# A change to a kernel

A Trainium2 kernel in Tile for eight cores. Each change is traced through the code before it is run; then its result is given, and at the end why.

## The inputs

From the reference program:

~~~python
D_MODEL = 1024
BATCH = 1
SEQ = 256
DEPTH = 1
MEM_LEN = 256
MOBA_HEADS = 8
MOBA_HEAD_DIM = 64
MOBA_BLOCK = 256
MOBA_TOPK = 3
MOBA_Q_CHUNK = 32
RET_HEADS = 4
RET_QK_DIM = 128
RET_V_DIM = 128
RET_CHUNK = 128
ROPE_BASE = 10000.0
MEM_HEADS = 4
MEM_HEAD_DIM = 128
REL_BUCKETS = 32
REL_MAX_DIST = 2048
D_FF = 2816
CONV_WIDTH = 3
EPS = 1e-6
NEG_INF = -1e30
MOBA_W = MOBA_HEADS * MOBA_HEAD_DIM
RET_QK_W = RET_HEADS * RET_QK_DIM
RET_V_W = RET_HEADS * RET_V_DIM
MEM_W = MEM_HEADS * MEM_HEAD_DIM
IN_SIZES = (MOBA_W, MOBA_W, MOBA_W, RET_QK_W, RET_QK_W, RET_V_W, RET_V_W, MEM_W, D_MODEL, D_MODEL, D_MODEL)
IN_SPLIT_AT = tuple(int(s) for s in np.cumsum(IN_SIZES)[:-1])
D_IN = int(sum(IN_SIZES))
kernel_name = "hybrid_moba_retention_memory_block"
_drawn_inputs = setup_float32
def setup_float32(seed: int = 0) -> dict:
    key = jax.random.key(0)
    ks = jax.random.split(key, 18)
    f32 = jnp.float32
    L = DEPTH
    def dense(k, shape, fan_in):
        return jax.random.normal(k, shape, f32) * fan_in ** -0.5
    def gain(k, shape):
        return 1.0 + 0.02 * jax.random.normal(k, shape, f32)
    return {
        "x": jax.random.normal(ks[0], (BATCH, SEQ, D_MODEL), f32),
        "mem": jax.random.normal(ks[1], (BATCH, MEM_LEN, D_MODEL), f32),
        "g_mix": gain(ks[2], (L, D_MODEL)),
        "w_in": dense(ks[3], (L, D_MODEL, D_IN), D_MODEL),
        "rel_bias": 0.5 * jax.random.normal(ks[4], (REL_BUCKETS, MOBA_HEADS), f32),
        "ret_gn_gain": gain(ks[5], (L, RET_V_W)),
        "g_mem": gain(ks[6], (L, D_MODEL)),
        "w_mem_kv": dense(ks[7], (L, D_MODEL, 2 * MEM_W), D_MODEL),
        "w_br_attn": dense(ks[8], (L, MOBA_W, D_MODEL), MOBA_W),
        "w_br_ret": dense(ks[9], (L, RET_V_W, D_MODEL), RET_V_W),
        "w_br_mem": dense(ks[10], (L, MEM_W, D_MODEL), MEM_W),
        "w_out": dense(ks[11], (L, D_MODEL, D_MODEL), D_MODEL),
        "g_ffn": gain(ks[12], (L, D_MODEL)),
        "w_up": dense(ks[13], (L, D_MODEL, 2 * D_FF), D_MODEL),
        "conv_w": dense(ks[14], (L, CONV_WIDTH, 2 * D_FF), CONV_WIDTH),
        "conv_b": 0.02 * jax.random.normal(ks[15], (L, 2 * D_FF), f32),
        "w_down": dense(ks[16], (L, D_FF, D_MODEL), D_FF),
        "g_final": gain(ks[17], (D_MODEL,)),
    }
def setup_float32(seed=0):
    import zlib
    import numpy as np
    out = dict(_drawn_inputs(seed))
    spreads = {}
    factors = {'g_mix': 3.677,
     'ret_gn_gain': 7.899,
     'g_mem': 8.0,
     'g_ffn': 13.132,
     'conv_b': 12.597,
     'g_final': 8.229,
     'rel_bias': 2.822}
    for name, (base, spread) in spreads.items():
        noise = np.random.default_rng([zlib.crc32(name.encode()), seed]).standard_normal(out[name].shape)
        drawn = base * np.exp(spread * noise) if base else spread * noise
        out[name] = jnp.asarray(drawn.astype(out[name].dtype))
    for name, factor in factors.items():
        out[name] = (out[name] * factor).astype(out[name].dtype)
    return out
def setup_inputs():
    return {k: jnp.asarray(v).astype(jnp.bfloat16) for k, v in setup_float32(0).items()}
~~~

## The kernel

This version passes the check below. Lines that stand in the diff are not repeated here, as marked.

~~~python
import math
import numpy as np
import ml_dtypes
import concourse.bass as bass
from concourse import mybir
BF = mybir.dt.bfloat16
F32 = mybir.dt.float32
AF = mybir.ActivationFunctionType
OP = mybir.AluOpType
AX = mybir.AxisListType
EPS = 1e-6
GROUP = [list(range(8))]
def input_shard_spec():
    r8 = ("core_a", "core_b", "hbm")
    return {
        "rel_bias": (None, r8),
        "w_br_attn": (None, None, r8),
        "w_br_ret": (None, None, r8),
        "w_br_mem": (None, None, r8),
        "w_out": (None, None, r8),
        "g_ffn": (None, r8),
        "w_down": (None, None, r8),
        "g_final": (r8,),
    }
def _bf(a):
    return np.ascontiguousarray(np.asarray(a, np.float32).astype(ml_dtypes.bfloat16))
def _constants():
    ident = np.eye(128, dtype=np.float32)
    half = 64
    inv = 10000.0 ** (-np.arange(half, dtype=np.float32) / half)
    ang = np.arange(256, dtype=np.float32)[:, None] * inv[None, :]
    cos, sin = np.cos(ang).T, np.sin(ang).T
    cos = np.concatenate([cos, cos], 0)
    sin = np.concatenate([sin, -sin], 0)
    rot = np.concatenate([cos, sin], 1)
    lg = np.log1p(-np.power(2.0, -5.0 - np.arange(4, dtype=np.float32)))
    j = np.arange(128)[:, None]
    i = np.arange(256)[None, :]
    dec = np.zeros((4, 128, 384), np.float32)
    for h in range(4):
        d0 = np.where(i >= j, np.exp(lg[h] * np.maximum(i - j, 0)), 0.0)
        d1 = np.where(i[:, :128] >= j, np.exp(lg[h] * np.maximum(i[:, :128] - j, 0)), 0.0)
        dec[h] = np.concatenate([d0, d1], 1) * (128 ** -0.5)
    onehot = np.zeros((33, 512), np.float32)
    for jj in range(511):
        d = jj - 255
        if d < 0:
            onehot[32, jj] = -1e30
            continue
        if d < 16:
            b = d
        else:
            b = 16 + int(np.float32(np.log(np.float32(d) / np.float32(16))) / np.float32(math.log(128.0)) * np.float32(16))
            b = min(b, 31)
        onehot[b, jj] = 1.0
    onehot[32, 511] = -1e30
    ident = np.concatenate([ident, ident[::-1]], 1)
    return _bf(ident), _bf(rot), _bf(dec), _bf(onehot)
def kernel(tc, ins, outs):
    nc = tc.nc
    out = outs[0]
    ident_np, rot_np, dec_np, onehot_np = _constants()
    ident_d = nc.inline_tensor(ident_np, "c_ident")
    rot_d = nc.inline_tensor(rot_np, "c_rot")
    dec_d = nc.inline_tensor(dec_np, "c_dec")
    onehot_d = nc.inline_tensor(onehot_np, "c_onehot")
    SYNC = mybir.DependencyInfo(mybir.DependencyClass.Sync, mybir.DependencyReason.DATA)
    def after(one, first):
        tc.add_manual_dep(one.ins, first.ins.name, SYNC)
    pid = nc.partition_id()
    is_ret = pid < 4
    role = pid // 4
    head = pid % 4
    w_in = ins["w_in"][0]
# ... lines 75 to 81 stand in the diff
        psm = st.enter_context(tc.psum_pool(name="psm", bufs=6))
        def T(shape, dt, name, pool=cp):
            return pool.tile(shape, dt, name=name)
        def PT(name):
            return pst.tile([128, 1024], BF, name=name, tag="tp")
        def PM(name):
            return psm.tile([128, 512], F32, name=name, tag="mm")
        relx = T([33, 1], BF, "relx")
        nc.vector.memset(relx[:], 1.0)
        warm = T([128, 128], BF, "warm")
        nc.vector.memset(warm[:], 0.0)
# ... lines 93 to 108 stand in the diff
            kw = {} if cond is None else dict(cond=cond)
            return nc.sync.dma_start(out=dst, in_=src, **kw)
        def pk(w):
            return w.rearrange("(p k) c -> p k c", k=8)
        wa = T([128, 8, 3, 64], BF, "wa")
        for s in range(3):
            wload(wa[:, :, s, :], pk(w_in[:, bass.ds(pid * 64 + 512 * s, 64)]))
        HALF = [slice(0, 128), slice(128, 256)]
        ya_all = T([128, 4, 256], BF, "ya_all")
        yr_all = T([128, 8, 256], BF, "yr_all")
        mg_all = [T([128, 8, 128], BF, f"mg_all{m}") for m in range(2)]
        h_all = [T([128, 8, 128], BF, f"h_all{m}") for m in range(2)]
        ss_all = [T([8, 128], F32, f"ss_all{m}") for m in range(2)]
        a_all = [[T([128, n, 128], BF, f"a_all{m}{i}") for i, n in enumerate((8, 8, 6))] for m in range(2)]
        f_all = [T([128, 8, 132], BF, f"f_all{m}") for m in range(2)]
        cc = st.enter_context(
            tc.collective(
                replica_groups=GROUP,
                shared_outs=[t[:] for t in (ya_all, yr_all, *mg_all, *h_all, *ss_all, *a_all[0], *a_all[1], *f_all)],
                sems=16,
            )
        )
        sems = list(cc.sems)
        def send(dst, src, pat, **sizes):
            s = sems.pop(0)
            inc = cc.remote_dma_broadcast_einops(dst, src, remote_sem=s, repeat=pat, sizes=sizes or None)
# ... lines 135 to 144 stand in the diff
            out=toep[:],
            in_=bass.AP(tensor=b0.tensor, offset=b0.offset + 128, ap=[list(b0.ap[0]), [1, 128], [1, 256]]),
        )
        m_sb = [T([128, 1024], BF, f"m{m}") for m in range(2)]
        m0_load = wload(m_sb[0][:], ins["mem"][0, 0:128, :], role)
        after(m0_load, brow_done)
        wload(m_sb[1][:], ins["mem"][0, 128:256, :], role)
        wload(gm[:, 1, :], ins["g_mem"][0].rearrange("(p k) -> p k", k=8))
        wq = T([128, 8, 128], BF, "wq")
        wload(wq[:], pk(w_in[:, bass.ds(pid * 128 + role * 1536 + 1536, 128)]))
        wkr = T([128, 8, 128], BF, "wkr")
        wvr = T([128, 8, 128], BF, "wvr")
        wgr = T([128, 8, 128], BF, "wgr")
        wkm = T([128, 8, 128], BF, "wkm")
# ... lines 159 to 197 stand in the diff
        def row_bcast(ps, col, nm):
# ... lines 199 to 217 stand in the diff
                            ident,
# ... lines 219 to 244 stand in the diff
        nc.vector.tensor_tensor(kT[:], qk[64:128, 0:256], xbc[64:128, :], OP.mult)
        va = T([128, 2, 64], BF, "va")
        vps = PM("vps")
        for m in range(2):
# ... lines 249 to 255 stand in the diff
                nc.vector.tensor_scalar(mx[:], mx[:], scale, None, OP.mult)
# ... lines 257 to 395 stand in the diff
        def uload(s, kk):
            return wload(
                wu[:, kk * 4 : kk * 4 + 4, s, :],
# ... lines 399 to 411 stand in the diff
        for m in range(2):
            pb = PM("pb")
            for h in range(4):
                nc.tensor.matmul(pb[:, 0:128], lhsT=wba[:, h, :], rhs=ya_all[:, h, HALF[m]], start=(h == 0), stop=(h == 3))
            for b in range(2):
                for r in range(4):
                    nc.tensor.matmul(
                        pb[:, b * 128 + 128 : b * 128 + 256], lhsT=wbr[:, b * 4 + r, :], rhs=yr_all[:, b * 4 + r, HALF[m]], start=(r == 0), stop=(r == 3)
                    )
            mp = wk.tile([128, 3, 128], F32, name="mp")
# ... lines 422 to 448 stand in the diff
            recv(mg_h[m])
            hp = PM("hp")
            nc.tensor.matmul(hp[:, 0:128], lhsT=xr[:, m, :], rhs=ident2[:], start=True, stop=False)
# ... lines 452 to 475 stand in the diff
            nc.vector.tensor_copy(ssr[:], ssp[0:1, 0:128])
            hnd, _ = send(ss_all[m][:], ssr[:], "R p f -> S (R p) f")
# ... lines 478 to 484 stand in the diff
            nc.tensor.matmul(sst[:, 0:1], lhsT=ss_all[m][:], rhs=ones8[:], start=True, stop=True)
# ... lines 486 to 536 stand in the diff
            hnd, _ = send(f_all[m][:], msg[:], "R p f -> S p R f")
            f_h.append(hnd)
        for m in range(2):
            recv(f_h[m])
            ssf = T([128, 1], F32, f"ssf{m}")
            nc.vector.reduce_sum(ssf[:], f_all[m][:, :, 128:130], axis=AX.XY)
            rsqrt_cols(ssf[:], ssf[:])
            o = T([128, 8, 128], BF, f"o{m}")
            nc.vector.tensor_scalar(o[:], f_all[m][:, :, 0:128], ssf[:], None, OP.mult)
            nc.sync.dma_start(out=out[0, HALF[m], :], in_=o[:].rearrange("p r c -> p (r c)"))
~~~

## The check

Each version is built for the chip and then run in the instruction-level simulator with its race detector on. The run must end, and the outputs must be finite and agree with the reference within bounds. A version can fail by a data race, a semaphore race, a deadlock, NaN or inf, wrong values, a read of memory that it has not written, or a refusal by the build. The simulator fills memory that was never written with NaN and refuses most reads of bytes that still belong to an earlier tile. Tile gives a tile its slot at its first write; tiles of one tag take their slots in the order in which the code first writes them, while other ready work may be reordered; a deadlock over slots is found when the kernel is built.

## Change 1, to the kernel above

~~~diff
--- before.py
+++ after.py
@@ -75,7 +75,7 @@
     w_kv = ins["w_mem_kv"][0]
     from contextlib import ExitStack
     with ExitStack() as st:
-        st.enter_context(tc.manual_schedule(engines={mybir.EngineType.SP}))
+        st.enter_context(tc.manual_schedule())
         cp = st.enter_context(tc.sbuf_pool(name="cp", bufs=1))
         wk = st.enter_context(tc.sbuf_pool(name="wk", bufs=2))
         pst = st.enter_context(tc.psum_pool(name="pst", bufs=2))
@@ -93,16 +93,18 @@
         wps = PM("wps")
         for _ in range(26):
             nc.tensor.matmul(wps[:, 0:128], lhsT=warm[:], rhs=warm[:], start=True, stop=True)
-        nc.scalar.dma_start(out=relx[0:32, :], in_=ins["rel_bias"][:, :])
-        oneh = T([33, 512], BF, "oneh")
-        nc.scalar.dma_start(out=oneh[:], in_=onehot_d[:])
-        x_sb = [T([128, 1024], BF, f"x{m}") for m in range(2)]
-        for m in range(2):
-            nc.sync.dma_start(out=x_sb[m][:], in_=ins["x"][0, m * 128 : (m + 1) * 128, :])
         idj = T([128, 256], BF, "idj")
         nc.scalar.dma_start(out=idj[:], in_=ident_d[:])
         ident = idj[:, 0:128]
         flip = idj[:, 128:256]
+        nc.gpsimd.dma_start(out=relx[0:32, :], in_=ins["rel_bias"][:, :])
+        oneh = T([33, 512], BF, "oneh")
+        nc.gpsimd.dma_start(out=oneh[:], in_=onehot_d[:])
+        hot = T([128, 1], F32, "hot")
+        nc.scalar.activation(hot[:], warm[:, 0:1], AF.Exp)
+        x_sb = [T([128, 1024], BF, f"x{m}") for m in range(2)]
+        for m in range(2):
+            nc.sync.dma_start(out=x_sb[m][:], in_=ins["x"][0, m * 128 : (m + 1) * 128, :])
         gm = T([128, 2, 8], BF, "gm")
         nc.sync.dma_start(out=gm[:, 0, :], in_=ins["g_mix"][0].rearrange("(p k) -> p k", k=8))
         def wload(dst, src, cond=None):
@@ -135,10 +137,24 @@
             return (s, inc, dst), cc.last_trigger
         def recv(h):
             cc.wait_inc(h[0], h[1], acquire=[h[2]])
+        onesb = T([128, 1], BF, "onesb")
+        nc.gpsimd.memset(onesb[:], 1.0)
+        mhalf = T([128, 2], F32, "mhalf")
+        nc.gpsimd.memset(mhalf[:], -0.5)
+        ones8 = T([8, 1], F32, "ones8")
+        nc.gpsimd.memset(ones8[:], 1.0)
+        onesq = T([128, 128], F32, "onesq")
+        nc.gpsimd.memset(onesq[:], 1.0)
+        ub = [[T([128, 258], BF, f"ub{s}{i}") for i in range(3)] for s in range(2)]
+        for s in range(2):
+            for i in range(3):
+                nc.gpsimd.memset(ub[s][i][:, 0:2], 0.0)
         bps = PM("bps")
         nc.tensor.matmul(bps[0:1, :], lhsT=relx[:], rhs=oneh[:], start=True, stop=True)
         brow = T([1, 512], BF, "brow")
         brow_done = nc.vector.tensor_copy(brow[:], bps[0:1, :])
+        ident32 = T([128, 128], F32, "ident32")
+        nc.gpsimd.tensor_copy(ident32[:], ident)
         toep = T([128, 256], BF, "toep")
         b0 = brow[:]
         nc.gpsimd.dma_start(
@@ -159,39 +175,34 @@
         wvm = T([128, 8, 128], BF, "wvm")
         rot = T([128, 512], BF, "rot")
         dec = T([128, 384], BF, "dec")
+        wload(rot[:], rot_d[:], is_ret)
         wload(wkr[:], pk(w_in[:, bass.ds(head * 128 + 2048, 128)]), is_ret)
         wload(wkm[:], pk(w_kv[:, bass.ds(head * 128, 128)]), role)
-        wload(rot[:], rot_d[:], is_ret)
         wload(wvr[:], pk(w_in[:, bass.ds(head * 128 + 2560, 128)]), is_ret)
         wload(wvm[:], pk(w_kv[:, bass.ds(head * 128 + 512, 128)]), role)
-        wload(dec[:], dec_d[bass.ds(head, 1), :, :].rearrange("o p f -> (o p) f"), is_ret)
-        wload(wgr[:], pk(w_in[:, bass.ds(head * 128 + 3072, 128)]), is_ret)
+        cw = T([8, 352], BF, "cw")
+        cwv = ins["conv_w"][0].rearrange("r (s c) -> s r c", s=2)
+        for s in range(2):
+            wload(cw[s * 3 : s * 3 + 3, :], cwv[s, :, bass.ds(pid * 352, 352)])
+        wload(cw[6:8, :], ins["conv_b"].rearrange("o (s c) -> (o s) c", s=2)[:, bass.ds(pid * 352, 352)])
         gn = T([128, 1], BF, "gn")
         wload(gn[:], ins["ret_gn_gain"][0][bass.ds(head * 128, 128)].rearrange("(p o) -> p o", o=1))
         gf = T([128, 1], BF, "gf")
         wload(gf[:], ins["g_ffn"][0].rearrange("(p o) -> p o", o=1))
+        wload(dec[:], dec_d[bass.ds(head, 1), :, :].rearrange("o p f -> (o p) f"), is_ret)
+        wload(wgr[:], pk(w_in[:, bass.ds(head * 128 + 3072, 128)]), is_ret)
         wz = T([128, 8, 3, 128], BF, "wz")
-        def zload(b):
-            return wload(wz[:, :, b, :], pk(w_in[:, bass.ds(pid * 128 + 4096 + 1024 * b, 128)]))
-        zload(0)
+        for b in range(3):
+            wload(wz[:, :, b, :], pk(w_in[:, bass.ds(pid * 128 + 4096 + 1024 * b, 128)]))
+        wba = T([128, 4, 128], BF, "wba")
+        wload(wba[:], ins["w_br_attn"][0].rearrange("(p h) c -> p h c", h=4))
+        wbr = T([128, 8, 128], BF, "wbr")
+        wload(wbr[:, 0:4, :], ins["w_br_ret"][0].rearrange("(h p) c -> p h c", p=128))
+        wload(wbr[:, 4:8, :], ins["w_br_mem"][0].rearrange("(h p) c -> p h c", p=128))
+        xr = T([128, 2, 128], BF, "xr")
+        wload(xr[:], ins["x"][0][:, bass.ds(pid * 128, 128)].rearrange("(m p) c -> p m c", p=128))
         gm32 = T([128, 2, 8], F32, "gm32")
         nc.vector.tensor_copy(gm32[:, 0, :], gm[:, 0, :])
-        ident32 = T([128, 128], F32, "ident32")
-        nc.gpsimd.tensor_copy(ident32[:], ident)
-        ident2 = T([128, 128], BF, "ident2")
-        nc.gpsimd.tensor_scalar(ident2[:], ident, 2.0, None, OP.mult)
-        onesb = T([128, 1], BF, "onesb")
-        nc.gpsimd.memset(onesb[:], 1.0)
-        mhalf = T([128, 2], F32, "mhalf")
-        nc.gpsimd.memset(mhalf[:], -0.5)
-        ones8 = T([8, 1], F32, "ones8")
-        nc.gpsimd.memset(ones8[:], 1.0)
-        onesq = T([128, 128], F32, "onesq")
-        nc.gpsimd.memset(onesq[:], 1.0)
-        ub = [[T([128, 258], BF, f"ub{s}{i}") for i in range(3)] for s in range(2)]
-        for s in range(2):
-            for i in range(3):
-                nc.gpsimd.memset(ub[s][i][:, 0:2], 0.0)
         def rsqrt_cols(dst, src):
             nc.gpsimd.tensor_scalar(dst, src, EPS, None, OP.add)
             nc.gpsimd.tensor_tensor(dst, dst, mhalf[:, 0 : src.shape[1]], OP.pow)
@@ -199,19 +210,21 @@
             dg = T([128, 128], F32, nm)
             nc.vector.tensor_scalar(dg[:], ident32[:], col, None, OP.mult)
             nc.tensor.matmul(ps, lhsT=onesq[:], rhs=dg[:], start=True, stop=True)
-        def norm_transpose(src, gi, nm):
-            dstT = T([128, 8, 256], BF, nm + "T")
+        def squares(src, nm):
             ss = T([128, 2], F32, nm + "ss")
             rs = T([128, 2], F32, nm + "rs")
             for m in range(2):
                 junk = wk.tile([128, 1024], BF, name="junk")
                 nc.scalar.activation(junk[:], src[m][:], AF.Square, scale=1.0 / 32.0, accum_out=ss[:, m : m + 1])
             rsqrt_cols(rs[:], ss[:])
+            return rs
+        def raw_transpose(src, gi, nm, on_act):
+            dstT = T([128, 8, 256], BF, nm + "T")
             for q in range(4):
                 tp = PT("tp")
-                for k2 in range(2):
-                    k = q * 2 + k2
-                    for m in range(2):
+                for m in range(2):
+                    for k2 in range(2):
+                        k = q * 2 + k2
                         nc.tensor.transpose(
                             tp[:, k2 * 256 + m * 128 : k2 * 256 + m * 128 + 128],
                             src[m][:].rearrange("t (p k) -> t k p", k=8)[:, k, :],
@@ -219,26 +232,30 @@
                         )
                 for k2 in range(2):
                     k = q * 2 + k2
-                    if k in (5, 7):
+                    if k in on_act:
                         nc.scalar.activation(dstT[:, k, :], tp[:, k2 * 256 : k2 * 256 + 256], AF.Copy, scale=gm32[:, gi, k : k + 1])
                     else:
                         nc.vector.tensor_scalar(dstT[:, k, :], tp[:, k2 * 256 : k2 * 256 + 256], gm32[:, gi, k : k + 1], None, OP.mult)
+            return dstT
+        def row_scale(rs, nm):
             rps = PM(nm + "rp")
             for m in range(2):
                 row_bcast(rps[:, HALF[m]], rs[:, m : m + 1], f"{nm}dg{m}")
             rbc = T([128, 256], F32, nm + "rbc")
             nc.scalar.activation(rbc[:], rps[:, 0:256], AF.Copy)
-            return dstT, rs, rbc
-        xT, xrs, xbc = norm_transpose(x_sb, 0, "x")
-        nc.vector.tensor_copy(gm32[:, 1, :], gm[:, 1, :])
+            return rbc
         def proj_T(ps, w, xt):
             for k in range(8):
                 nc.tensor.matmul(ps, lhsT=w(k), rhs=xt[:, k, :], start=(k == 0), stop=(k == 7))
         def proj_N(ps, w, xt, m):
             for k in range(8):
                 nc.tensor.matmul(ps, lhsT=xt[:, k, HALF[m]], rhs=w(k), start=(k == 0), stop=(k == 7))
+        xrs = squares(x_sb, "x")
+        xT = raw_transpose(x_sb, 0, "x", (5, 7))
+        nc.vector.tensor_copy(gm32[:, 1, :], gm[:, 1, :])
         qk = PM("qk")
         proj_T(qk[:, 0:256], lambda k: wa[:, k, 0:2, :], xT)
+        xbc = row_scale(xrs, "x")
         qT = T([64, 256], BF, "qT")
         kT = T([64, 256], BF, "kT")
         nc.vector.scalar_tensor_tensor(qT[:], qk[0:64, 0:256], 0.125, xbc[0:64, :], OP.mult, OP.mult)
@@ -249,7 +266,23 @@
             proj_N(vps[:, m * 64 : m * 64 + 64], lambda k: wa[:, k, 2, :], xT, m)
         for m in range(2):
             nc.scalar.activation(va[:, m, :], vps[:, m * 64 : m * 64 + 64], AF.Copy, scale=xrs[:, m : m + 1])
-        def softmax(ps, n, scale, dst, nm):
+        rq = PM("rq")
+        proj_T(rq[:, 0:256], lambda k: wq[:, k, :], xT)
+        gf32 = T([128, 1], F32, "gf32")
+        nc.gpsimd.tensor_scalar(gf32[:], gf[:], 0.5, None, OP.mult)
+        ident2 = T([128, 128], BF, "ident2")
+        nc.gpsimd.tensor_scalar(ident2[:], ident, 2.0, None, OP.mult)
+        pn = T([128, 384], BF, "pn")
+        sc = []
+        for m in range(2):
+            s = PM("s")
+            n = 128 * (m + 1)
+            nc.tensor.matmul(s[:, 0:n], lhsT=qT[:, HALF[m]], rhs=kT[:, 0:n], start=True, stop=False)
+            nc.tensor.matmul(s[:, 0:128], lhsT=toep[:, HALF[m]], rhs=flip, start=False, stop=(m == 0))
+            if m == 1:
+                nc.tensor.matmul(s[:, 128:256], lhsT=toep[:, 0:128], rhs=flip, start=False, stop=True)
+            sc.append(s)
+        def softmax_a(ps, n, scale, nm):
             mx = T([128, 1], F32, nm + "mx")
             nc.vector.reduce_max(mx[:], ps, axis=AX.X, negate=True)
             if scale is not None:
@@ -257,139 +290,158 @@
             sm = T([128, 1], F32, nm + "sm")
             p = T([128, n], BF, nm + "p")
             nc.scalar.activation(p[:], ps, AF.Exp, bias=mx[:], scale=1.0 if scale is None else scale, accum_out=sm[:])
+            return p, sm
+        def softmax_b(p, sm, dst):
             nc.vector.reciprocal(sm[:], sm[:])
             nc.vector.tensor_scalar(dst, p[:], sm[:], None, OP.mult)
-        pn = T([128, 384], BF, "pn")
-        for m in range(2):
-            s = PM("s")
-            n = 128 * (m + 1)
-            nc.tensor.matmul(s[:, 0:n], lhsT=qT[:, HALF[m]], rhs=kT[:, 0:n], start=True, stop=False)
-            nc.tensor.matmul(s[:, 0:128], lhsT=toep[:, HALF[m]], rhs=flip, start=False, stop=(m == 0))
-            if m == 1:
-                nc.tensor.matmul(s[:, 128:256], lhsT=toep[:, 0:128], rhs=flip, start=False, stop=True)
-            softmax(s[:, 0:n], n, None, pn[:, 0:128] if m == 0 else pn[:, 128:384], f"sa{m}")
-        tpa = PT("tpa")
-        for b in range(3):
-            nc.tensor.transpose(tpa[:, b * 128 : b * 128 + 128], pn[:, b * 128 : b * 128 + 128], ident)
         pT = T([128, 384], BF, "pT")
-        nc.vector.tensor_copy(pT[:], tpa[:, 0:384])
-        yps = PM("yps")
-        nc.tensor.matmul(yps[0:64, 0:256], lhsT=va[:, 0, :], rhs=pT[:, 0:256], start=True, stop=False)
-        nc.tensor.matmul(yps[0:64, 128:256], lhsT=va[:, 1, :], rhs=pT[:, 256:384], start=False, stop=True)
         yaT = T([64, 256], BF, "yaT")
-        nc.vector.tensor_copy(yaT[:], yps[0:64, 0:256])
-        ya_h, ya_t = send(ya_all[:], yaT[:], "R (a h) f -> S (R a) h f", a=16, h=4)
-        z1 = zload(1)
-        after(z1, ya_t)
-        wba = T([128, 4, 128], BF, "wba")
-        wload(wba[:], ins["w_br_attn"][0].rearrange("(p h) c -> p h c", h=4))
-        xr = T([128, 2, 128], BF, "xr")
-        wload(xr[:], ins["x"][0][:, bass.ds(pid * 128, 128)].rearrange("(m p) c -> p m c", p=128))
-        gn32 = T([128, 1], F32, "gn32")
-        nc.gpsimd.tensor_scalar(gn32[:], gn[:], 0.5, None, OP.mult)
-        gf32 = T([128, 1], F32, "gf32")
-        nc.gpsimd.tensor_scalar(gf32[:], gf[:], 0.5, None, OP.mult)
         yT = T([128, 256], BF, "yT")
         qT2 = T([128, 512], BF, "qT2")
         vr = T([128, 2, 128], BF, "vr")
-        ps = PM("rqk")
-        proj_T(ps[:, 0:256], lambda k: wq[:, k, :], xT)
+        tz = T([128, 3, 256], BF, "tz")
+        def moba_max(m):
+            n = 128 * (m + 1)
+            return softmax_a(sc[m][:, 0:n], n, None, f"sa{m}")
+        def moba_pT():
+            tpa = PT("tpa")
+            for b in range(3):
+                nc.tensor.transpose(tpa[:, b * 128 : b * 128 + 128], pn[:, b * 128 : b * 128 + 128], ident)
+            nc.scalar.activation(pT[:], tpa[:, 0:384], AF.Copy)
+        def moba_y():
+            yps = PM("yps")
+            nc.tensor.matmul(yps[0:64, 0:256], lhsT=va[:, 0, :], rhs=pT[:, 0:256], start=True, stop=False)
+            nc.tensor.matmul(yps[0:64, 128:256], lhsT=va[:, 1, :], rhs=pT[:, 256:384], start=False, stop=True)
+            nc.scalar.activation(yaT[:], yps[0:64, 0:256], AF.Copy)
+        def z_proj(b):
+            zp = PM("zp")
+            proj_T(zp[:, 0:256], lambda k: wz[:, k, b, :], xT)
+            return zp
+        def z_gate(zp, b):
+            zs = wk.tile([128, 256], F32, name="zs")
+            nc.vector.tensor_tensor(zs[:], zp[:, 0:256], xbc[:], OP.mult)
+            nc.scalar.activation(tz[:, b, :], zs[:], AF.Tanh, scale=0.5)
         guard = tc.If(is_ret)
         with guard as arm:
+            gn32 = T([128, 1], F32, "gn32")
+            nc.gpsimd.tensor_scalar(gn32[:], gn[:], 0.5, None, OP.mult)
+            xh = T([128, 2], F32, "xh")
+            nc.gpsimd.tensor_scalar(xh[:], xrs[:], 0.5, None, OP.mult)
             rotx = T([128, 2, 256], F32, "rotx")
             for e in range(2):
-                nc.vector.tensor_tensor(rotx[:, e, :], rot[:, e * 256 : e * 256 + 256], xbc[:], OP.mult)
+                nc.gpsimd.tensor_tensor(rotx[:, e, :], rot[:, e * 256 : e * 256 + 256], xbc[:], OP.mult)
             t1 = T([128, 512], F32, "t1")
             t2 = T([128, 512], F32, "t2")
-            def rotary(e):
+            def rotary(ps, e):
                 c = slice(e * 256, e * 256 + 256)
-                nc.vector.tensor_tensor(t1[:, c], ps[:, c], rotx[:, 0, :], OP.mult)
-                nc.vector.tensor_tensor(t2[0:64, c], ps[64:128, c], rotx[64:128, 1, :], OP.mult)
-                nc.vector.tensor_tensor(t2[64:128, c], ps[0:64, c], rotx[0:64, 1, :], OP.mult)
+                p = ps[:, 0:256]
+                nc.vector.tensor_tensor(t1[:, c], p, rotx[:, 0, :], OP.mult)
+                nc.vector.tensor_tensor(t2[0:64, c], p[64:128, :], rotx[64:128, 1, :], OP.mult)
+                nc.vector.tensor_tensor(t2[64:128, c], p[0:64, :], rotx[0:64, 1, :], OP.mult)
                 nc.vector.tensor_tensor(qT2[:, c], t1[:, c], t2[:, c], OP.add)
-            rotary(0)
-            proj_T(ps[:, 256:512], lambda k: wkr[:, k, :], xT)
-            rotary(1)
+            e0 = moba_max(0)
+            e1 = moba_max(1)
+            rk = PM("rk")
+            proj_T(rk[:, 0:256], lambda k: wkr[:, k, :], xT)
+            softmax_b(*e0, pn[:, 0:128])
+            softmax_b(*e1, pn[:, 128:384])
+            moba_pT()
+            rotary(rq, 0)
             vps2 = PM("rv")
-            gps = PM("rg")
-            for m in range(2):
-                proj_N(vps2[:, m * 128 : m * 128 + 128], lambda k: wvr[:, k, :], xT, m)
-                nc.scalar.activation(vr[:, m, :], vps2[:, m * 128 : m * 128 + 128], AF.Copy, scale=xrs[:, m : m + 1])
+            for m in range(2):
+                proj_N(vps2[:, HALF[m]], lambda k: wvr[:, k, :], xT, m)
+            moba_y()
+            for m in range(2):
+                nc.scalar.activation(vr[:, m, :], vps2[:, HALF[m]], AF.Copy, scale=xrs[:, m : m + 1])
+            rotary(rk, 1)
             sp = PM("rs")
             nc.tensor.matmul(sp[:, 0:256], lhsT=qT2[:, 256:384], rhs=qT2[:, 0:256], start=True, stop=True)
             nc.tensor.matmul(sp[:, 256:384], lhsT=qT2[:, 384:512], rhs=qT2[:, 128:256], start=True, stop=True)
             sd = T([128, 384], BF, "sd")
             nc.vector.tensor_tensor(sd[:], sp[:, 0:384], dec[:], OP.mult)
+            gps = PM("rg")
+            for m in range(2):
+                proj_N(gps[:, HALF[m]], lambda k: wgr[:, k, :], xT, m)
             yp = PM("ryp")
             nc.tensor.matmul(yp[:, 0:128], lhsT=sd[:, 0:128], rhs=vr[:, 0, :], start=True, stop=True)
             nc.tensor.matmul(yp[:, 128:256], lhsT=sd[:, 128:256], rhs=vr[:, 0, :], start=True, stop=False)
             nc.tensor.matmul(yp[:, 128:256], lhsT=sd[:, 256:384], rhs=vr[:, 1, :], start=False, stop=True)
+            tg = T([128, 256], F32, "tg")
+            gg = T([128, 256], F32, "gg")
+            for m in range(2):
+                nc.scalar.activation(tg[:, HALF[m]], gps[:, HALF[m]], AF.Tanh, scale=xh[:, m : m + 1])
+            z0 = z_proj(0)
             mv = T([128, 2, 2], F32, "mv")
             for m in range(2):
                 bst = T([128, 6], F32, f"bst{m}")
-                nc.vector.bn_stats(bst[:], yp[:, m * 128 : m * 128 + 128])
+                nc.vector.bn_stats(bst[:], yp[:, HALF[m]])
                 nc.vector.bn_aggr(mv[:, m, :], bst[:])
             rsd = T([128, 2], F32, "rsd")
             rsqrt_cols(rsd[:], mv[:, :, 1])
             nc.gpsimd.tensor_tensor(rsd[:], rsd[:], xrs[:], OP.mult)
-            xh = T([128, 2], F32, "xh")
-            nc.vector.tensor_scalar(xh[:], xrs[:], 0.5, None, OP.mult)
+            for m in range(2):
+                nc.vector.scalar_tensor_tensor(gg[:, HALF[m]], tg[:, HALF[m]], 1.0, gps[:, HALF[m]], OP.add, OP.mult)
+            yc = T([128, 256], F32, "yc")
+            for m in range(2):
+                nc.vector.scalar_tensor_tensor(yc[:, HALF[m]], yp[:, HALF[m]], mv[:, m, 0:1], gg[:, HALF[m]], OP.subtract, OP.mult)
+            z_gate(z0, 0)
             tpr = PT("tpr")
-            tg = T([128, 256], F32, "tg")
-            gg = T([128, 256], F32, "gg")
-            for m in range(2):
-                sl = slice(m * 128, m * 128 + 128)
-                proj_N(gps[:, sl], lambda k: wgr[:, k, :], xT, m)
-                nc.scalar.activation(tg[:, sl], gps[:, sl], AF.Tanh, scale=xh[:, m : m + 1])
-                nc.vector.scalar_tensor_tensor(gg[:, sl], tg[:, sl], 1.0, gps[:, sl], OP.add, OP.mult)
-            for m in range(2):
-                sl = slice(m * 128, m * 128 + 128)
-                yn = T([128, 128], F32, f"yn{m}")
-                nc.vector.tensor_scalar(yn[:], yp[:, sl], mv[:, m, 0:1], rsd[:, m : m + 1], OP.subtract, OP.mult)
+            for m in range(2):
                 yg = T([128, 128], BF, f"yg{m}")
-                nc.vector.tensor_tensor(yg[:], yn[:], gg[:, sl], OP.mult)
-                nc.tensor.transpose(tpr[:, sl], yg[:], ident)
+                nc.vector.tensor_scalar(yg[:], yc[:, HALF[m]], rsd[:, m : m + 1], None, OP.mult)
+                nc.tensor.transpose(tpr[:, HALF[m]], yg[:], ident)
             nc.vector.tensor_scalar(yT[:], tpr[:, 0:256], gn32[:], None, OP.mult)
+            z1 = z_proj(1)
+            z_gate(z1, 1)
         with arm.Else():
-            mT, mrs, mbc = norm_transpose(m_sb, 1, "m")
-            nc.scalar.activation(qT2[:, 0:256], ps[:, 0:256], AF.Copy)
-            proj_T(ps[:, 256:512], lambda k: wkm[:, k, :], mT)
-            nc.vector.tensor_tensor(qT2[:, 256:512], ps[:, 256:512], mbc[:], OP.mult)
+            mrs = squares(m_sb, "m")
+            e0 = moba_max(0)
+            e1 = moba_max(1)
+            mT = raw_transpose(m_sb, 1, "m", (1, 3, 5, 7))
+            softmax_b(*e0, pn[:, 0:128])
+            softmax_b(*e1, pn[:, 128:384])
+            moba_pT()
+            mbc = row_scale(mrs, "m")
+            nc.vector.tensor_copy(qT2[:, 0:256], rq[:, 0:256])
+            rk = PM("rk")
+            proj_T(rk[:, 0:256], lambda k: wkm[:, k, :], mT)
+            moba_y()
+            nc.vector.tensor_tensor(qT2[:, 256:512], rk[:, 0:256], mbc[:], OP.mult)
             xsc = T([128, 2], F32, "xsc")
-            nc.vector.tensor_scalar(xsc[:], xrs[:], 128 ** -0.5, None, OP.mult)
+            nc.gpsimd.tensor_scalar(xsc[:], xrs[:], 128 ** -0.5, None, OP.mult)
             vps2 = PM("mv")
             for m in range(2):
-                proj_N(vps2[:, m * 128 : m * 128 + 128], lambda k: wvm[:, k, :], mT, m)
-                nc.scalar.activation(vr[:, m, :], vps2[:, m * 128 : m * 128 + 128], AF.Copy, scale=mrs[:, m : m + 1])
+                proj_N(vps2[:, HALF[m]], lambda k: wvm[:, k, :], mT, m)
             sp = PM("ms")
             pm = T([128, 2, 256], BF, "pm")
             for m in range(2):
-                nc.tensor.matmul(sp[:, m * 256 : m * 256 + 256], lhsT=qT2[:, m * 128 : m * 128 + 128], rhs=qT2[:, 256:512], start=True, stop=True)
-            for m in range(2):
-                softmax(sp[:, m * 256 : m * 256 + 256], 256, xsc[:, m : m + 1], pm[:, m, :], f"sm{m}")
+                nc.tensor.matmul(sp[:, m * 256 : m * 256 + 256], lhsT=qT2[:, HALF[m]], rhs=qT2[:, 256:512], start=True, stop=True)
+            es = [softmax_a(sp[:, m * 256 : m * 256 + 256], 256, xsc[:, m : m + 1], f"sm{m}") for m in range(2)]
+            for m in range(2):
+                nc.scalar.activation(vr[:, m, :], vps2[:, HALF[m]], AF.Copy, scale=mrs[:, m : m + 1])
+            z0 = z_proj(0)
+            for m in range(2):
+                softmax_b(*es[m], pm[:, m, :])
             tpm = PT("tpm")
-            for kt in range(2):
-                for m in range(2):
+            for m in range(2):
+                for kt in range(2):
                     nc.tensor.transpose(tpm[:, kt * 256 + m * 128 : kt * 256 + m * 128 + 128], pm[:, m, kt * 128 : kt * 128 + 128], ident)
             pmT = T([128, 512], BF, "pmT")
             nc.vector.tensor_copy(pmT[:], tpm[:, 0:512])
+            z_gate(z0, 0)
             yp = PM("myp")
             for kt in range(2):
                 nc.tensor.matmul(yp[:, 0:256], lhsT=vr[:, kt, :], rhs=pmT[:, kt * 256 : kt * 256 + 256], start=(kt == 0), stop=(kt == 1))
             nc.vector.tensor_copy(yT[:], yp[:, 0:256])
-        yr_h, yr_t = send(yr_all[:], yT[:], "R p f -> S p R f")
-        z2 = zload(2)
-        after(z2, yr_t)
-        wbr = T([128, 8, 128], BF, "wbr")
-        wload(wbr[:, 0:4, :], ins["w_br_ret"][0].rearrange("(h p) c -> p h c", p=128))
-        wload(wbr[:, 4:8, :], ins["w_br_mem"][0].rearrange("(h p) c -> p h c", p=128))
+            z1 = z_proj(1)
+            z_gate(z1, 1)
+        ya_h, _ = send(ya_all[:], yaT[:], "R (a h) f -> S (R a) h f", a=16, h=4)
+        yr_h, _ = send(yr_all[:], yT[:], "R p f -> S p R f")
+        tick = T([1, 1], BF, "tick")
+        heads_done = nc.vector.tensor_copy(tick[:], yT[0:1, 0:1])
         wo = T([128, 8, 128], BF, "wo")
-        wload(wo[:], ins["w_out"][0].rearrange("(p h) c -> p h c", h=8))
-        cw = T([8, 352], BF, "cw")
-        cwv = ins["conv_w"][0].rearrange("r (s c) -> s r c", s=2)
-        for s in range(2):
-            wload(cw[s * 3 : s * 3 + 3, :], cwv[s, :, bass.ds(pid * 352, 352)])
-        wload(cw[6:8, :], ins["conv_b"].rearrange("o (s c) -> (o s) c", s=2)[:, bass.ds(pid * 352, 352)])
+        wo_load = wload(wo[:], ins["w_out"][0].rearrange("(p h) c -> p h c", h=8))
+        after(wo_load, heads_done)
         gfin = T([128, 128], BF, "gfin")
         wload(gfin[:], ins["g_final"][:].rearrange("(o c) -> o c", o=1).to_broadcast([128, 128]))
         wu = T([128, 8, 2, 352], BF, "wu")
@@ -399,13 +451,23 @@
                 ins["w_up"][0][kk * 512 : kk * 512 + 512, bass.ds(pid * 352 + 2816 * s, 352)].rearrange("(k p) c -> p k c", p=128),
             )
         uload(0, 0)
-        tz = T([128, 3, 256], BF, "tz")
-        for b in range(3):
-            zp = PM("zp")
-            proj_T(zp[:, 0:256], lambda k: wz[:, k, b, :], xT)
-            zs = wk.tile([128, 256], F32, name="zs")
-            nc.vector.tensor_tensor(zs[:], zp[:, 0:256], xbc[:], OP.mult)
-            nc.scalar.activation(tz[:, b, :], zs[:], AF.Tanh, scale=0.5)
+        z2 = z_proj(2)
+        z_gate(z2, 2)
+        nc.scalar.activation(hot[:], warm[:, 0:1], AF.Gelu)
+        cps = PT("cps")
+        cws = T([128, 3, 8], F32, "cws")
+        diag = {}
+        for i in range(3):
+            n = 128 if i < 2 else 96
+            nc.tensor.transpose(cps[0:n, i * 8 : i * 8 + 8], cw[:].rearrange("e (a h) -> e a h", h=22)[:, :, i * 8 : i * 8 + n // 16], ident[0:8, 0:8])
+            nc.vector.tensor_copy(cws[0:n, i, :], cps[0:n, i * 8 : i * 8 + 8])
+            for s in range(2):
+                if s == 1 and i < 2:
+                    continue
+                for t in range(3):
+                    d = T([n, n], BF, f"dg{i}{s}{t}")
+                    nc.vector.tensor_scalar(d[:], ident[0:n, 0:n], cws[0:n, i, s * 3 + t : s * 3 + t + 1], None, OP.mult)
+                    diag[i, s, t] = d
         recv(ya_h)
         recv(yr_h)
         mg_h = []
@@ -422,27 +484,11 @@
             nc.vector.scalar_tensor_tensor(mp[:], tz[:, :, HALF[m]], 1.0, pb[:, 0:384].rearrange("p (b f) -> p b f", b=3), OP.add, OP.mult)
             nc.vector.tensor_tensor(mp[:, 0, :], mp[:, 0, :], mp[:, 1, :], OP.add)
             mg = T([128, 128], BF, f"mg{m}")
-            nc.vector.tensor_tensor(mg[:], mp[:, 0, :], mp[:, 2, :], OP.add)
-            hnd, trig = send(mg_all[m][:], mg[:], "R (a h) f -> S (R a) h f", a=16, h=8)
+            mg_done = nc.vector.tensor_tensor(mg[:], mp[:, 0, :], mp[:, 2, :], OP.add)
+            hnd, _ = send(mg_all[m][:], mg[:], "R (a h) f -> S (R a) h f", a=16, h=8)
             mg_h.append(hnd)
             u = uload(m, 1 - m)
-            after(u, trig)
-        cps = PT("cps")
-        cws = T([128, 3, 8], F32, "cws")
-        for i in range(3):
-            n = 128 if i < 2 else 96
-            nc.tensor.transpose(cps[0:n, i * 8 : i * 8 + 8], cw[:, i * 128 : i * 128 + n], ident[0:8, 0:8])
-            nc.vector.tensor_copy(cws[0:n, i, :], cps[0:n, i * 8 : i * 8 + 8])
-        diag = {}
-        for i in range(3):
-            n = 128 if i < 2 else 96
-            for s in range(2):
-                if s == 1 and i < 2:
-                    continue
-                for t in range(3):
-                    d = T([n, n], BF, f"dg{i}{s}{t}")
-                    nc.gpsimd.tensor_scalar(d[:], ident[0:n, 0:n], cws[0:n, i, s * 3 + t : s * 3 + t + 1], None, OP.mult)
-                    diag[i, s, t] = d
+            after(u, mg_done)
         hT = T([128, 256], BF, "hT")
         h_h, ss_h = [], []
         for m in range(2):
@@ -452,24 +498,20 @@
             for h in range(8):
                 nc.tensor.matmul(hp[:, 0:128], lhsT=wo[:, h, :], rhs=mg_all[m][:, h, :], start=False, stop=(h == 7))
             hg = T([128, 128], BF, f"hg{m}")
-            nc.vector.tensor_scalar(hg[:], hp[:, 0:128], gf32[:], None, OP.mult)
-            hnd, trig = send(h_all[m][:], hg[:], "R p f -> S p R f")
+            hg_done = nc.vector.tensor_scalar(hg[:], hp[:, 0:128], gf32[:], None, OP.mult)
+            hsq = T([128, 128], BF, f"hsq{m}")
+            nc.scalar.activation(hsq[:], hp[:, 0:128], AF.Square, scale=0.5 / 32.0)
+            hnd, _ = send(h_all[m][:], hg[:], "R p f -> S p R f")
             h_h.append(hnd)
             if m == 0:
                 u = uload(1, 1)
-                after(u, trig)
+                after(u, hg_done)
             else:
                 wd = T([128, 22, 128], BF, "wd")
-                wdv = ins["w_down"][0].rearrange("(r j) c -> r j c", j=352)
+                wdv = ins["w_down"][0].rearrange("(p h) c -> p h c", h=22)
                 for i, n in enumerate((8, 8, 6)):
-                    for r in range(8):
-                        w = wload(
-                            wd[r * 16 : r * 16 + 16, i * 8 : i * 8 + n, :],
-                            wdv[r, i * 128 : i * 128 + 16 * n, :].rearrange("(a h) c -> a h c", h=n),
-                        )
-                        after(w, trig)
-            hsq = T([128, 128], BF, f"hsq{m}")
-            nc.scalar.activation(hsq[:], hp[:, 0:128], AF.Square, scale=0.5 / 32.0)
+                    w = wload(wd[:, i * 8 : i * 8 + n, :], wdv[:, i * 8 : i * 8 + n, :])
+                    after(w, hg_done)
             ssp = PM("ssp")
             nc.tensor.matmul(ssp[0:1, 0:128], lhsT=onesb[:], rhs=hsq[:], start=True, stop=True)
             ssr = T([1, 128], F32, f"ssr{m}")
@@ -478,7 +520,9 @@
             ss_h.append(hnd)
             nc.scalar.activation(hT[:, HALF[m]], hp[:, 0:128], AF.Copy, scale=0.5)
         a_h = [[], []]
-        for m in range(2):
+        rstds = []
+        ups = {}
+        def ffn_stat(m):
             recv(h_h[m])
             recv(ss_h[m])
             sst = PM("sst")
@@ -486,51 +530,110 @@
             rs2 = T([128, 1], F32, f"rs2{m}")
             nc.vector.tensor_scalar(rs2[:], sst[:, 0:1], EPS, None, OP.add)
             nc.gpsimd.tensor_tensor(rs2[:], rs2[:], mhalf[:, 0:1], OP.pow)
+            return sst, rs2
+        def ffn_rstd(m, sst, rs2):
             row_bcast(sst[:, 128:256], rs2[:], f"hdg{m}")
             rstd = T([128, 128], F32, f"rstd{m}")
             nc.scalar.activation(rstd[:], sst[:, 128:256], AF.Copy)
+            return rstd
+        def ffn_up(m, i, s):
+            n = 128 if i < 2 else 96
+            up = PM("up")
+            for k in range(8):
+                nc.tensor.matmul(up[0:n, 0:128], lhsT=wu[:, k, s, :].rearrange("p (a h) -> p a h", h=22)[:, :, i * 8 : i * 8 + n // 16], rhs=h_all[m][:, k, :], start=(k == 0), stop=(k == 7))
+            ups[m, i, s] = up
+        def ffn_u(m, i, s, rstd):
+            n = 128 if i < 2 else 96
+            nc.vector.tensor_tensor(ub[s][i][0:n, m * 128 + 2 : m * 128 + 130], ups[m, i, s][0:n, 0:128], rstd[0:n, :], OP.mult)
+        def ffn_conv(m, i, s):
+            n = 128 if i < 2 else 96
+            u = ub[s][i]
             lo = m * 128
-            for i in range(3):
-                n = 128 if i < 2 else 96
-                conv = []
-                for s in range(2):
-                    up = PM("up")
-                    for k in range(8):
-                        nc.tensor.matmul(up[0:n, 0:128], lhsT=wu[:, k, s, i * 128 : i * 128 + n], rhs=h_all[m][:, k, :], start=(k == 0), stop=(k == 7))
-                    u = ub[s][i]
-                    nc.vector.tensor_tensor(u[0:n, lo + 2 : lo + 130], up[0:n, 0:128], rstd[0:n, :], OP.mult)
-                    if (i, s, 0) in diag:
-                        cv = up[0:n, 128:256]
-                        for t in range(3):
-                            nc.tensor.matmul(cv, lhsT=diag[i, s, t][:], rhs=u[0:n, lo + t : lo + t + 128], start=(t == 0), stop=(t == 2))
-                        conv.append(cv)
-                    else:
-                        c0 = wk.tile([128, 128], F32, name="c0")
-                        nc.scalar.activation(c0[0:n, :], u[0:n, lo : lo + 128], AF.Copy, scale=cws[0:n, i, s * 3 : s * 3 + 1])
-                        c1 = wk.tile([128, 128], F32, name="c1")
-                        nc.vector.scalar_tensor_tensor(c1[0:n, :], u[0:n, lo + 1 : lo + 129], cws[0:n, i, s * 3 + 1 : s * 3 + 2], c0[0:n, :], OP.mult, OP.add)
-                        c2 = wk.tile([128, 128], F32, name="c2")
-                        nc.vector.scalar_tensor_tensor(c2[0:n, :], u[0:n, lo + 2 : lo + 130], cws[0:n, i, s * 3 + 2 : s * 3 + 3], c1[0:n, :], OP.mult, OP.add)
-                        conv.append(c2[0:n, :])
-                ge = wk.tile([128, 128], F32, name="ge")
-                nc.scalar.activation(ge[0:n, :], conv[0], AF.Gelu, bias=cws[0:n, i, 6:7])
-                ac = T([n, 128], BF, f"ac{m}{i}")
-                nc.vector.scalar_tensor_tensor(ac[:], conv[1], cws[0:n, i, 7:8], ge[0:n, :], OP.add, OP.mult)
-                hnd, _ = send(a_all[m][i][:], ac[:], "R (a h) f -> S (R a) h f", a=16, h=n // 16)
-                a_h[m].append(hnd)
+            if (i, s, 0) in diag:
+                cv = ups[m, i, s][0:n, 128:256]
+                for t in range(3):
+                    nc.tensor.matmul(cv, lhsT=diag[i, s, t][:], rhs=u[0:n, lo + t : lo + t + 128], start=(t == 0), stop=(t == 2))
+                return cv
+            c0 = wk.tile([128, 128], F32, name="c0")
+            nc.scalar.activation(c0[0:n, :], u[0:n, lo : lo + 128], AF.Copy, scale=cws[0:n, i, s * 3 : s * 3 + 1])
+            c1 = wk.tile([128, 128], F32, name="c1")
+            nc.vector.scalar_tensor_tensor(c1[0:n, :], u[0:n, lo + 1 : lo + 129], cws[0:n, i, s * 3 + 1 : s * 3 + 2], c0[0:n, :], OP.mult, OP.add)
+            c2 = wk.tile([128, 128], F32, name="c2")
+            nc.vector.scalar_tensor_tensor(c2[0:n, :], u[0:n, lo + 2 : lo + 130], cws[0:n, i, s * 3 + 2 : s * 3 + 3], c1[0:n, :], OP.mult, OP.add)
+            return c2[0:n, :]
+        def ffn_act(m, i, cg, cu):
+            n = 128 if i < 2 else 96
+            ge = wk.tile([128, 128], F32, name="ge")
+            nc.scalar.activation(ge[0:n, :], cg, AF.Gelu, bias=cws[0:n, i, 6:7])
+            ac = T([n, 128], BF, f"ac{m}{i}")
+            nc.vector.scalar_tensor_tensor(ac[:], cu, cws[0:n, i, 7:8], ge[0:n, :], OP.add, OP.mult)
+            hnd, _ = send(a_all[m][i][:], ac[:], "R (a h) f -> S (R a) h f", a=16, h=n // 16)
+            a_h[m].append(hnd)
+        dps = [None, None]
+        def down(m, i):
+            if i == 0:
+                dps[m] = PM("dp")
+                nc.tensor.matmul(dps[m][:, 0:128], lhsT=hT[:, HALF[m]], rhs=ident, start=True, stop=False)
+            recv(a_h[m][i])
+            n = (8, 8, 6)[i]
+            for h in range(n):
+                nc.tensor.matmul(dps[m][:, 0:128], lhsT=a_all[m][i][:, h, :], rhs=wd[:, i * 8 + h, :], start=False, stop=(i == 2 and h == n - 1))
+        st0 = ffn_stat(0)
+        for i, s in ((0, 0), (0, 1), (1, 0), (1, 1)):
+            ffn_up(0, i, s)
+        r0 = ffn_rstd(0, *st0)
+        st1 = ffn_stat(1)
+        for i, s in ((0, 0), (0, 1), (1, 0), (1, 1)):
+            ffn_u(0, i, s, r0)
+        ffn_up(0, 2, 0)
+        cg = ffn_conv(0, 0, 0)
+        cu = ffn_conv(0, 0, 1)
+        ffn_act(0, 0, cg, cu)
+        r1 = ffn_rstd(1, *st1)
+        ffn_up(0, 2, 1)
+        ffn_u(0, 2, 0, r0)
+        ffn_u(0, 2, 1, r0)
+        cg = ffn_conv(0, 1, 0)
+        cu = ffn_conv(0, 1, 1)
+        ffn_act(0, 1, cg, cu)
+        ffn_up(1, 0, 0)
+        cg = ffn_conv(0, 2, 0)
+        cu = ffn_conv(0, 2, 1)
+        ffn_act(0, 2, cg, cu)
+        ffn_up(1, 0, 1)
+        ffn_u(1, 0, 0, r1)
+        ffn_u(1, 0, 1, r1)
+        ffn_up(1, 1, 0)
+        cg = ffn_conv(1, 0, 0)
+        cu = ffn_conv(1, 0, 1)
+        ffn_act(1, 0, cg, cu)
+        ffn_up(1, 1, 1)
+        ffn_u(1, 1, 0, r1)
+        ffn_u(1, 1, 1, r1)
+        ffn_up(1, 2, 0)
+        cg = ffn_conv(1, 1, 0)
+        cu = ffn_conv(1, 1, 1)
+        ffn_up(1, 2, 1)
+        ffn_u(1, 2, 0, r1)
+        ffn_u(1, 2, 1, r1)
+        ffn_act(1, 1, cg, cu)
+        down(0, 0)
+        cg = ffn_conv(1, 2, 0)
+        cu = ffn_conv(1, 2, 1)
+        ffn_act(1, 2, cg, cu)
+        down(0, 1)
+        down(0, 2)
         f_h = []
         for m in range(2):
-            dp = PM("dp")
-            nc.tensor.matmul(dp[:, 0:128], lhsT=hT[:, HALF[m]], rhs=ident, start=True, stop=False)
-            for i, n in enumerate((8, 8, 6)):
-                recv(a_h[m][i])
-                for h in range(n):
-                    nc.tensor.matmul(dp[:, 0:128], lhsT=a_all[m][i][:, h, :], rhs=wd[:, i * 8 + h, :], start=False, stop=(i == 2 and h == n - 1))
+            if m == 1:
+                for i in range(3):
+                    down(1, i)
+            dp = dps[m]
             msg = T([128, 132], BF, f"msg{m}")
             sq2 = T([128, 1], F32, f"sq2{m}")
             junk2 = wk.tile([128, 128], F32, name="junk2")
             nc.scalar.activation(junk2[:], dp[:, 0:128], AF.Square, scale=1.0 / 32.0, accum_out=sq2[:])
-            nc.vector.memset(msg[:, 130:132], 0.0)
+            nc.gpsimd.memset(msg[:, 130:132], 0.0)
             nc.vector.tensor_tensor(msg[:, 0:128], dp[:, 0:128], gfin[:], OP.mult)
             nc.vector.tensor_copy(msg[:, 128:129], sq2[:])
             nc.vector.tensor_tensor(msg[:, 129:130], sq2[:], msg[:, 128:129], OP.subtract)
~~~

### Trace

1. The hunks, in order.
   - `manual_schedule()` loses its engine set.
   - The `relx` and `oneh` loads move to the gpsimd queue; `hot` is new.
   - Constants and `ub` memsets move earlier. Loads are reordered, and `wz`, `wba`, `wbr`, `xr` and `cw` come up.
   - `norm_transpose` becomes `squares`, `raw_transpose` and `row_scale`.
   - `rq` and both `s` tiles (tag `mm`) are filled before the If. `softmax` is split.
   - The arms are rewritten: attention, retention or memory, and two z projections. Both sends follow the arms.
   - `cps`, `cws` and `diag` move up. The channel order becomes `(a h)` with h=22, and `wd` loads in three pieces.
   - The FFN is split into helpers called in a hand-written order; `down` interleaves.

2. Moved constants: who writes before the first read? `warm` is memset before `hot` reads it, and nothing consumes `hot`. `relx` is memset to 1.0 whole, then rows 0:32 are loaded, so row 32 stays 1.0. `idj` is loaded ahead of the `ident32` copy. `gm32[:, 1, :]` is still written before the memory arm scales by it. `cw` rows 0:3, 3:6 and 6:8 are all loaded. Tile derives the semaphores for these tracked accesses.

3. `mm` slots before the If, six in all. First writes run wps, bps, qk, xrp, vps, rq, s, s. `wps` ends with its 26 matmuls and `bps` with `brow`. The remaining six are qk, xrp, vps, rq, s0 and s1, which is exactly six. The readers of qk, xrp and vps (`qT`/`kT`, `rbc`, `va`) are written before or beside them and need no later slot.

4. Could the arms starve? Take the harsh case: rq, s0 and s1 have readers in both arms, so suppose they stay held to the end of the If. Three slots remain.
   - Retention arm: rk, rv, yps make three. `yps` is read by the `yaT` copy, rv by the `vr` copies, rk by `rotary(rk, 1)`, all written before `sp`. Then sp, whose reader `sd` precedes gps; then gps and yp; then z0 makes gps, yp, zp, three again. `yc` and `gg` retire yp and gps, and `z_gate(z0, 0)` retires zp before z1.
   - Memory arm: mrp is retired by `mbc`; rk and yps make two, both read before mv's first write; mv and ms make two, both read before z0; then myp, then z1.
   The peak is three, so the harsh case fits.

5. `tp` slots, two: each raw-transpose tile has its copies written directly after it; `tpa`, `tpr`/`tpm` and `cps` likewise. No third is needed while two lack readers.

6. Duplicate names in `cp` (bufs=1): `sa0mx`, `sa0sm`, `sa0p` and the m=1 set are created in both arms. If a tag is shared, each has its last reader (in `softmax_a` or `softmax_b`) within its own arm, before the Else writes. It closes there.

7. FFN slots. st0's `sst` is read by `rstd` before st1. Then come four ups, sst1 and up(0,2,0): six. The next, up(0,2,1), follows `ffn_act(0, 0, ...)` and `ffn_rstd(1)`; up000, up001 and sst1 are then done. Live: 010, 020, 021. Later, up(1,0,0) follows act(0,1), and the count stays at or below four. At `down(0, 0)` the live ones are dp0, up(1,2,0), up(1,2,1) and perhaps a retiring pair: five at most. `dps[1]` comes after those. No cycle.

8. Could PSUM accumulation be broken by interleaving? `dps[0]` opens with `start=True` and stays open while convolutions run, but they write `ups` in other banks. Within an up bank, the convolution's start at columns 128:256 clears the bank's bits, by the Trainium skill's PSUM page; the 0:128 group has by then ended and been read by `ffn_u`, which the convolution needs. `vps2` and `gps` halves finish one group before the next starts.

9. Is the new channel order consistent? For i=1, lhsT is 16 by 8 with stride 22: output row a*8+h is channel a*22+8+h. `cw` is sliced alike, so `cws` rows match. The send puts row (a h) at partition R*16+a, slot h. `wd` partition p, column 8+h is w_down row p*22+8+h = R*352+a*22+8+h. It matches. For i=2, n//16=6 and columns 16:22 end exactly at 22. The 3-D lhsT has a precedent in `wa[:, k, 0:2, :]`; the transpose input of shape [8, 16, 8] is new, and its partition step is still one row.

10. Convolution history: `ffn_u(0, i, s)` writes columns 2:130 and m=1 writes 130:258. The m=1 taps start at 128, 129 and 130, so all are written; columns 0:2 are memset. Every `(1, i, s)` convolution follows its m=0 counterpart. `c0`, `c1`, `c2` apply only for s=1, i<2, with `wk` bufs 2 and a consumer soon after.

11. Arithmetic in the retention arm: formerly (yp-mean)*rsd times gg; now `yc` is (yp-mean)*gg, then `yg` multiplies by rsd. The product is equal. `pT` and `yaT` are produced in both arms, `tz` 0 and 1 in both, 2 outside.

12. Operands: `rot`, `xbc`, `xrs`, `gn`, `mv` and `msg`, which gpsimd takes, are all SBUF. `yc` and `gg` have one PSUM tensor each, as the PSUM page requires. `rotx` pairs start on the same partition; `t2` pairs PSUM with SBUF.

13. Semaphores and cores: sends are ya, yr, mg×2, h×2, ss×2, a×6, f×2 = 16, matching `sems=16`, outside the arms, so every core pops the same order. Does a receive precede a send that another core needs? `down(0, 0)` waits for a_h[0][0], sent long before on every core; the last a-send precedes `down(0, 1)`. `recv(h_h[1])` follows both h sends. No cross-core cycle.

14. SP order: `wo_load` waits on `tick` after the arms, and all arm operands that SP loads (`wz`, `dec`, `wgr`, `wvm` among them) are loaded earlier on that queue. `wu` gets (0,0), (0,1), (1,0), (1,1): complete. The `wd` loads wait for `hg_done`, a vector write that needs no `wd`.

15. Weighing: no step leads to a failure. The riskiest new access is the six-slot `mm` allocation across the If, closed by `z_gate(z0, 0)` and the earlier readers keeping three slots sufficient; next is the 3-D transpose operand, whose builder check is not printed. The forecast is that the version passes.

Verdict before the run: it passes the check (chance of passing: 77 in 100).

### Result

The version was refused by the build.

~~~text
AssertionError: matmul: the stationary operand (lhsT) lowers to [[352, 8], [22, 16], [1, 8]], which must be a [K, M] pattern with exactly one free dimension (got 3 dims including the partition dim); slice or rearrange lhsT so its free dims merge (the compiler back end: "RHS AP can only have one free dimension")
~~~

## Trying a fix

The message prints the stationary operand as [step, count] pairs. Row step 352 and 8 rows fit `cw`, a [8, 352] tile, so the first transpose, with i=0, is refused: its input is the stationary operand. The new view `(a h)` with h=22, cut to 8 of h, gives free pairs [22, 16] and [1, 8]. They would merge only if the outer step were 8, and it is 22. `ffn_up` takes the same cut of `wu` (six of 22 for i=2) and would be refused next. `wa[:, k, 0:2, :]` is no precedent: its step 64 equals its inner count, so it merges. Both operands need one run of n channels. Block i then holds channels i*128+a*(n//16)+h, so `wd` must follow that order per sender r, or the sums pair wrong rows. Permuted loads or copies would need more new patterns; only the channel order goes back.

~~~diff
--- before.py
+++ after.py
@@ -460,5 +460,5 @@
         for i in range(3):
             n = 128 if i < 2 else 96
-            nc.tensor.transpose(cps[0:n, i * 8 : i * 8 + 8], cw[:].rearrange("e (a h) -> e a h", h=22)[:, :, i * 8 : i * 8 + n // 16], ident[0:8, 0:8])
+            nc.tensor.transpose(cps[0:n, i * 8 : i * 8 + 8], cw[:, i * 128 : i * 128 + n], ident[0:8, 0:8])
             nc.vector.tensor_copy(cws[0:n, i, :], cps[0:n, i * 8 : i * 8 + 8])
             for s in range(2):
@@ -509,8 +509,12 @@
             else:
                 wd = T([128, 22, 128], BF, "wd")
-                wdv = ins["w_down"][0].rearrange("(p h) c -> p h c", h=22)
+                wdv = ins["w_down"][0].rearrange("(r j) c -> r j c", j=352)
                 for i, n in enumerate((8, 8, 6)):
-                    w = wload(wd[:, i * 8 : i * 8 + n, :], wdv[:, i * 8 : i * 8 + n, :])
-                    after(w, hg_done)
+                    for r in range(8):
+                        w = wload(
+                            wd[r * 16 : r * 16 + 16, i * 8 : i * 8 + n, :],
+                            wdv[r, i * 128 : i * 128 + 16 * n, :].rearrange("(a h) c -> a h c", h=n),
+                        )
+                        after(w, hg_done)
             ssp = PM("ssp")
             nc.tensor.matmul(ssp[0:1, 0:128], lhsT=onesb[:], rhs=hsq[:], start=True, stop=True)
@@ -541,5 +545,5 @@
             up = PM("up")
             for k in range(8):
-                nc.tensor.matmul(up[0:n, 0:128], lhsT=wu[:, k, s, :].rearrange("p (a h) -> p a h", h=22)[:, :, i * 8 : i * 8 + n // 16], rhs=h_all[m][:, k, :], start=(k == 0), stop=(k == 7))
+                nc.tensor.matmul(up[0:n, 0:128], lhsT=wu[:, k, s, i * 128 : i * 128 + n], rhs=h_all[m][:, k, :], start=(k == 0), stop=(k == 7))
             ups[m, i, s] = up
         def ffn_u(m, i, s, rstd):
~~~

Both stationary operands become one contiguous run of 128 or 96 channels. Row a*(n//16)+h is sent to partition R*16+a, slot h, where `wd` now holds w_down row R*352+i*128+a*(n//16)+h, so the values should agree. The 24 `wd` loads are forms that the passing kernel used and add no space. What remains is what the refusal hid: the fully manual order, the PSUM slots across the If and names shared by the arms. Chance of passing: 80 in 100.

The patched version passed the check.

The run confirms that plain channel slices for `cw` and `wu`, with `wd` loaded to match, pass the check; the patched version was not run on a chip. The patch cures the fault for the check. With the channel order the three `wd` loads become 24 again. No run tested the hunks singly. The loads of `cw` and `wu` were another place to mend, by permuting channels there.

## Why change 1 failed

The rule that decides the case comes from the build's message: a stationary operand has one free dimension after merging, and a transpose's input counts as one. Before the change both operands were plain slices `i * 128 : i * 128 + n`, a single run, and the `wd` loads carried the regrouping into `(a h)` on the DMA side, where the kernel passed with it.

On a chip. The build refuses this version, so no program exists and nothing reaches a chip.

The trace in hindsight. Step 9 failed. It states "lhsT is 16 by 8 with stride 22" and then says "The 3-D lhsT has a precedent in `wa[:, k, 0:2, :]`", without asking whether either pattern merges. The step's own numbers and the shape `[128, 8, 3, 64]` of `wa` were enough to tell the two apart, and the removed lines used a plain slice. It also accepted the transpose input because the partition step is one row, which leaves the free dimensions untested; step 15 then left that operand to a builder check.

The channel matching in step 9 was right but beside the fault. The slot count of step 7, the bank argument of step 8 and the semaphore count of step 13 are in line with the pass of the patched version.

To carry over. When a change rearranges and slices the lhsT of a matmul without `perf_mode=DoubleRow`, or a transpose's input, check that the free dimensions merge into one: where more than one has a count above 1, each outer step must equal the next inner step times that inner count. An operand that built because its dimensions merge is no precedent for one whose dimensions do not.
